# A change to a kernel

A Trainium2 kernel in Tile. Each change is traced through the code before it is run; then its result is given, and at the end why.

## The inputs

From the reference program:

~~~python
D_MODEL = 2048
BATCH = 1
SEQ = 256
DEPTH = 1
N_META = 16
HEAD_DIM = 64
RWKV_HEADS = 16
RWKV_WIDTH = RWKV_HEADS * HEAD_DIM
FOX_HEADS = 16
FOX_WIDTH = FOX_HEADS * HEAD_DIM
DECAY_LORA = 96
AAA_LORA = 96
GATE_LORA = 256
D_FF = -(-8 * D_MODEL // (3 * 256)) * 256
Q_BLOCK = 128
RMS_EPS = 1e-6
GN_EPS = 64e-5
ATTN_SCALE = HEAD_DIM ** -0.5
RWKV_SPLITS = (RWKV_WIDTH, 2 * RWKV_WIDTH, 3 * RWKV_WIDTH,
               3 * RWKV_WIDTH + DECAY_LORA, 3 * RWKV_WIDTH + DECAY_LORA + AAA_LORA)
RWKV_COLS = 3 * RWKV_WIDTH + DECAY_LORA + AAA_LORA + GATE_LORA
FOX_SPLITS = (FOX_WIDTH, 2 * FOX_WIDTH, 3 * FOX_WIDTH)
FOX_COLS = 3 * FOX_WIDTH + FOX_HEADS
N_IN = RWKV_COLS + FOX_COLS + 2 * D_MODEL
F32 = jnp.float32
HYENA_WIDTH = 1024
CONV_WIDTH = 3
FILTER_EMB_DIM = 33
FILTER_HIDDEN = 64
DECAY_TARGET = 1e-2
FAST_DECAY_PCT = 0.3
SLOW_DECAY_PCT = 1.5
DECAY_SHIFT = 0.05
N_HEADS = 8
QK_NOPE_DIM = 128
QK_ROPE_DIM = 64
V_HEAD_DIM = 128
Q_LORA_RANK = 512
def setup_inputs(seed=0):
    out = dict(first_inputs(seed))
    for name, value in second_inputs(seed + 1).items():
        if name != "x":
            out[name + "_2"] = value
    return out
def setup_inputs(seed=0):
    import zlib
    import numpy as np
    out = dict(_drawn_inputs(seed))
    spreads = {}
    factors = {'rwkv_w2': 4.346,
     'rwkv_a0': 2.86,
     'rwkv_k_k': 20.358,
     'rwkv_gn_b': 6.341,
     'fox_q_norm_g': 5.404,
     'fox_k_norm_g': 3.992,
     'hyena_conv_b_2': 3.141,
     'filt_b1_2': 3.743,
     'filt_b2_2': 3.249,
     'ffn_conv_b_2': 5.384,
     'rwkv_gn_w': 2.736,
     'q_norm_gain_2': 2.67}
    for name, (base, spread) in spreads.items():
        noise = np.random.default_rng([zlib.crc32(name.encode()), seed]).standard_normal(out[name].shape)
        drawn = base * np.exp(spread * noise) if base else spread * noise
        out[name] = __import__('jax').numpy.asarray(drawn.astype(out[name].dtype))
    for name, factor in factors.items():
        out[name] = (out[name] * factor).astype(out[name].dtype)
    return out
~~~

## The kernel

This version passes the check below. Parts that the changes do not touch are left out, as marked.

~~~python
import math
from contextlib import ExitStack
import numpy as np
import concourse.bacc as bacc
import concourse.bass as bass
import concourse.tile as tile
from concourse import mybir
from concourse.bass_utils import run_bass_kernel_spmd
F32 = mybir.dt.float32
F32R = mybir.dt.float32r
AF = mybir.ActivationFunctionType
ALU = mybir.AluOpType
AX = mybir.AxisListType
PSUM = bass.MemoryType.PSUM
P = 128
D = 2048
KT = D // P
S = 256
NM = 16
T = S + NM
PAD = 48
L = PAD + T
NC5 = L // 64
HID = 5632
HT = HID // P
C0 = math.exp(-0.5)
BIG = 1e30
PIECE = 8
ROOM = PIECE * (P + 16)
# ... lines 30 to 38 left out
    at, pos = {}, 0
    for n, w in names:
        at[n] = (pos, w)
        pos += w
    return at, pos
COLS, NCOLS = col_layout()
GATES_PER_PAIR = (2, 0, 2, 3, 3, 2, 2, 2, 0)
def in_order():
    out = [("wf", 0), ("ad", 0), ("gd", 0), ("gd", 1)]
    g = 0
    for j in range(9):
        if j < 8:
            out += [("k", j), ("v", j), ("r", j)]
        if j:
            out += [("fk", j - 1), ("fq", j - 1), ("fv", j - 1)]
        for _ in range(GATES_PER_PAIR[j]):
            out.append(("g", g))
            g += 1
    return out + [("g", i) for i in range(g, 32)]
def layout(names):
    at, pos = {}, 0
    for n, w in names:
        at[n] = (pos, w)
        pos += w
    return at, pos
CON, NCON = layout([("ident", 128), ("ones", 128), ("bo", 128), ("i64", 64), ("z30", 30), ("eps", 2)])
CRW, NCRW = layout([("gmask", 128), ("lev", 5 * 64), ("scan", L)])
CFX, NCFX = layout([("caus", 2 * T)])
CML, NCML = layout([("perm", 128), ("cos", S), ("sin", S)])
CHY, NCHY = layout([("dft", 2 * 512), ("idft", 4 * S)])
CFI, NCFI = layout([("zpos", S), ("win", 2 * 1024)])
def shape_constants():
    p = np.arange(P)
    half = p // 64
    def pack(at, n, **vs):
        c = np.zeros((P, n), np.float32)
        for k, v in vs.items():
            s, w = at[k]
            c[:, s : s + w] = np.asarray(v, np.float32).reshape(P, w)
        return c
    z30 = np.zeros((P, 30))
    z30[p, 14 + half] = 1.0
    con = pack(CON, NCON, ident=np.eye(P), ones=np.ones((P, P)),
               bo=half[:, None] == half[None, :], i64=np.concatenate([np.eye(64)] * 2), z30=z30,
               eps=np.tile([[1e-6, 64e-5]], (P, 1)))
# ... lines 84 to 88 left out
    sc = np.ones((P, L))
# ... lines 90 to 98 left out
    cml = pack(CML, NCML, perm=pm, cos=np.concatenate([co] * 4), sin=np.concatenate([-si, si] * 2))
# ... lines 100 to 122 left out
class Builder:
    def __init__(self, nc, tc, a, o, upto, ctx):
        self.nc, self.tc, self.a, self.o, self.upto, self.ctx = nc, tc, a, o, upto, ctx
        self.n = 0
        self.nbank = 0
        self.banks = "dabc"
        self.pending = {}
    def pool(self, ctx, name, bufs=1, space=None, side=None, reuse="tile"):
        kw = {"reuse_waits": reuse}
        if space is not None:
            kw["space"] = space
        if side is not None:
            kw["side"] = side
        return ctx.enter_context(self.tc.tile_pool(name=name, bufs=bufs, **kw))
    def tl(self, pool, shape, tag, dt=F32, bufs=None):
        self.n += 1
        kw = {} if bufs is None else {"bufs": bufs}
        return pool.tile(list(shape), dt, tag=tag, name=f"{tag}_{self.n}", **kw)
    def ps(self, tag, shape=(P, 512)):
        self.n += 1
        return self.psum[tag].tile([P, 512], F32, tag=tag, name=f"ps{tag}_{self.n}")
    def col(self, n, i=0):
        s, w = COLS[n]
        assert i < w
        return self.cols[:, s + i : s + i + 1]
    def con(self, n, rows=P):
        s, w = CON[n]
        return self.cons[:rows, s : s + w]
    def dump(self, name, ap):
        if name in self.o:
            self.nc.sync.dma_start(out=self.o[name], in_=ap)
    def split(self, src, hi, lo):
        self.nc.scalar.copy(hi, src)
        self.nc.vector.tensor_tensor(out=lo, in0=src, in1=hi.bitcast(F32), op=ALU.subtract)
    def weights(self, src, kt, pools=None, size=PIECE, tag="w", off=0, pitch=P):
        nc = self.nc
        praw, phi, plo = pools or (self.wraw, self.whi, self.wlo)
        w = self.tl(praw, [P, size, P], "wr")
        if pools:
            wh, wl = (self.tl(p, [P, size, P], tag + q, F32R) for p, q in ((phi, "h"), (plo, "l")))
        else:
            wh, wl = (self.tl(p, [P, ROOM], tag + q, F32R) for p, q in ((phi, "h"), (plo, "l")))
            at = 0 if pitch > P else off
            wh, wl = (x[:, at : at + size * pitch].rearrange("p (k c) -> p k c", k=size) for x in (wh, wl))
            wh, wl = (x[:, :, off - at : off - at + P] for x in (wh, wl))
        with self.tc.high_priority(offset=2000):
            nc.sync.dma_start(out=w[:, :kt], in_=src)
            self.split(w[:, :kt], wh[:, :kt], wl[:, :kt])
        return wh, wl
    def mm3(self, out, wh, wl, xh, xl, start, stop):
        nc = self.nc
        nc.tensor.matmul(out, lhsT=wh, rhs=xh, start=start, stop=False)
        nc.tensor.matmul(out, lhsT=wl, rhs=xh, start=False, stop=False)
        nc.tensor.matmul(out, lhsT=wh, rhs=xl, start=False, stop=stop)
    def stream(self, name, off=0, away=(), pitch=P):
        w = self.a[name]
        for i in range(w.shape[0]):
            o = off(i) if callable(off) else off
            wh, wl = self.weights(w[i], PIECE, off=(o + 16) % 64 if i in away else o, pitch=pitch)
            for k in range(PIECE):
                yield wh[:, k], wl[:, k]
    def dense(self, out, st, kt, xh, xl, tok):
        for k in range(kt):
            wh, wl = next(st)
            self.mm3(out, wh, wl, xh[:, k, tok], xl[:, k, tok], k == 0, k == kt - 1)
    def group(self, out, st, kt, xh, xl, toks, bring):
        for k in range(kt):
            bring(k)
            for ps, tok in zip(out, toks):
                wh, wl = next(st)
                self.mm3(ps, wh, wl, xh[:, k, tok], xl[:, k, tok], k == 0, k == kt - 1)
    def bank(self):
        self.nbank += 1
        return self.ps(self.banks[self.nbank % len(self.banks)])[:, :S]
    def gained(self, src, gain, hi, lo):
        self.last = self.nc.scalar.activation(out=hi, in_=src, func=AF.Copy, scale=gain)
        self.nc.vector.scalar_tensor_tensor(out=lo, in0=src, scalar=gain, in1=hi.bitcast(F32), op0=ALU.mult, op1=ALU.subtract)
    def sumsq(self, acc, src, first):
        nc = self.nc
        if first:
            nc.scalar.activation(out=acc, in_=src, func=AF.Square)
            return
        if id(acc) in self.pending:
            nc.gpsimd.tensor_tensor(out=acc, in0=acc, in1=self.pending[id(acc)], op=ALU.add)
        sq = self.tl(self.small, [P, S], "ssq", bufs=2)
        nc.scalar.activation(out=sq, in_=src, func=AF.Square)
        self.pending[id(acc)] = sq
    def total(self, acc, n=S):
        ps = self.ps("c")[:, :n]
        last = self.pending.pop(id(acc), None)
        self.nc.tensor.matmul(ps, lhsT=self.con("ones"), rhs=acc, start=True, stop=last is None)
        if last is not None:
            self.nc.tensor.matmul(ps, lhsT=self.con("ones"), rhs=last, start=False, stop=True)
        return ps
    def squares(self, out, src):
        nc = self.nc
        def add(a, b, n):
            nc.vector.tensor_tensor(out=out[:, a : a + n], in0=out[:, a : a + n], in1=out[:, b : b + n], op=ALU.add)
        for k in range(0, KT, 4):
            nc.scalar.activation(out=out[:, k : k + 4], in_=src[:, k : k + 4], func=AF.Square)
            if k:
                add(0, k, 4)
        add(0, 2, 2)
        add(0, 1, 1)
    def headsum(self, ps, w, src, n, pool=None):
        hi, lo = (self.tl(pool or self.small, [P, L if pool is None else n], t)[:, :n] for t in ("rs_r", "rs_q"))
        hi = hi.bitcast(F32R)
        lo = lo.bitcast(F32R)
        self.split(src, hi, lo)
        self.nc.tensor.matmul(ps, lhsT=w, rhs=hi, start=True, stop=False)
        self.nc.tensor.matmul(ps, lhsT=w, rhs=lo, start=False, stop=True)
    def warm_rsqrt(self, src):
        t = self.tl(self.small, [P, 1], "warm")
        self.nc.scalar.activation(out=t, in_=src, func=AF.Abs_reciprocal_sqrt)
    def rstd(self, out, ss, n, scale, eps, floor=None, pool=None, warm=None):
        nc = self.nc
        v = self.tl(pool or self.small, [P, L if pool is None else n], "rs_v")[:, :n]
        r = self.tl(pool or self.small, [P, L if pool is None else n], "rs_r")[:, :n]
        q = self.tl(pool or self.small, [P, L if pool is None else n], "rs_q")[:, :n]
        if floor is None:
            at = (1e-6, 64e-5).index(eps)
            nc.scalar.activation(out=r, in_=ss, func=AF.Abs_reciprocal_sqrt, scale=scale, bias=self.con("eps")[:, at : at + 1])
            nc.vector.tensor_scalar(out=v, in0=ss, scalar1=scale, scalar2=eps, op0=ALU.mult, op1=ALU.add)
        else:
            nc.vector.tensor_scalar(out=v, in0=ss, scalar1=floor, scalar2=None, op0=ALU.max)
            nc.scalar.activation(out=r, in_=v, func=AF.Abs_reciprocal_sqrt)
        nc.scalar.activation(out=q, in_=r, func=AF.Square)
        for x in (r, q) if warm is not None else ():
            nc.tensor.matmul(warm, lhsT=self.con("ones"), rhs=x, start=True, stop=True)
        nc.vector.scalar_tensor_tensor(out=q, in0=q, scalar=-0.5, in1=v, op0=ALU.mult, op1=ALU.mult)
        nc.vector.scalar_tensor_tensor(out=out, in0=q, scalar=1.5, in1=r, op0=ALU.add, op1=ALU.mult)
    def run(self):
# ... lines 255 to 260 left out
        self.wraw = self.pool(ctx, "wraw", 3)
        self.whi = self.pool(ctx, "whi", 3)
# ... lines 263 to 265 left out
        self.acc = self.tl(g, [P, S], "acc")
        real = slice(NM, T)
        al = slice(0, S)
        spill = nc.dram_tensor("spill_h", (P, KT, S), F32, kind="Internal").ap()
        spill2 = nc.dram_tensor("spill_h2", (P, KT, S), F32, kind="Internal").ap()
# ... lines 271 to 344 left out
    def residual(self, i, ps, gain, xh, xl):
        h = self.h[:, i]
        self.nc.vector.tensor_tensor(out=h, in0=ps, in1=h, op=ALU.add)
        self.sumsq(self.acc, h, i == 0)
        self.gained(h, self.col(gain, i), xh[:, i], xl[:, i])
# ... lines 350 to 376 left out
        nc, w, w2 = self.nc, self.pfx, self.pfx2
        ident = self.con("ident")
        kn = self.headnorm(self.proj("fk", j, 0), 0, w, w2, "fk", self.col("kg"))
        qn = self.headnorm(self.proj("fq", j, NM), NM, w, w2, "fq", self.qgs)
        ps = self.proj("fv", j, 0)
# ... lines 382 to 384 left out
        ps = self.ps("b").rearrange("p (c x) -> p c x", c=4)
# ... lines 386 to 422 left out
    def headnorm(self, ps, t0, w, w2, tag, gain):
# ... lines 424 to 429 left out
        ps = self.ps("b")[:, :n]
# ... lines 431 to 434 left out
        return zn
    def softmax(self, sc, mx, sign, w2):
        nc = self.nc
        sm = self.tl(w2, [P, 1], "smx_s")
        nc.scalar.activation(out=sc, in_=sc, func=AF.Exp, scale=sign, bias=mx, accum_out=sm)
        nc.vector.reciprocal(out=sm, in_=sm)
        nc.vector.tensor_scalar(out=sc, in0=sc, scalar1=sm, scalar2=None, op0=ALU.mult)
    def phase_merge(self, pa, mh, ml, filters):
        nc, a = self.nc, self.a
        al = slice(0, S)
        w = self.pool(pa, "pmgy")
        w2 = self.pool(pa, "pmg", 2)
        ys = []
        for n, sp in (("ya", self.sp_ya), ("yb", self.sp_yb)):
            yh, yl = (self.tl(w, [P, 8, S], n + q, F32R) for q in "hl")
            ys.append((sp, yh, yl))
        for j, k in ((0, 2), (2, 2), (4, 2), (6, 2)):
            for sp, yh, yl in ys:
                y = self.tl(w, [P, 2, S], "yraw", bufs=2)
                with self.tc.high_priority(offset=1500):
                    nc.gpsimd.dma_start(out=y, in_=sp[j : j + k].rearrange("j p s -> p j s"))
                    self.split(y, yh[:, j : j + k], yl[:, j : j + k])
        st = self.stream("w_ab", 48)
        self.banks = "dac"
        for i in range(KT):
# ... lines 460 to 465 left out
            for q in range(2):
                ps = self.bank()
                self.dense(ps, st, 8, *ys[q][1:], al)
                nc.vector.scalar_tensor_tensor(out=g[:, q], in0=g[:, q], scalar=1.0, in1=ps, op0=ALU.add, op1=ALU.mult)
            m = self.tl(w2, [P, S], "merged")
# ... lines 471 to 477 left out
    def phase_glu(self, xh, xl, hh, hl):
        nc, a = self.nc, self.a
        al = slice(0, S)
        R = self.R[:, :S]
        with ExitStack() as c:
            w2 = self.pool(c, "pglu", 2)
            st = self.stream("w_gu", 48, (2, 6))
            for i in range(HT):
                ps = self.bank()
                self.dense(ps, st, KT, xh, xl, al)
                g = self.tl(w2, [P, S], "glu_g")
                nc.vector.tensor_tensor(out=g, in0=ps, in1=R, op=ALU.mult)
                nc.scalar.activation(out=g, in_=g, func=AF.Silu)
                ps = self.bank()
                self.dense(ps, st, KT, xh, xl, al)
                u = self.tl(w2, [P, S], "glu_u")
                nc.vector.tensor_tensor(out=u, in0=ps, in1=R, op=ALU.mult)
                nc.vector.tensor_tensor(out=u, in0=u, in1=g, op=ALU.mult)
                self.split(u, hh[:, i], hl[:, i])
    def conv3(self, ps, taps, bias, R, w2, tag):
        nc = self.nc
        p = self.tl(w2, [P, S + 2], "conv_p")
        nc.gpsimd.memset(p[:, 0:1], 0.0)
        nc.gpsimd.memset(p[:, S + 1 : S + 2], 0.0)
        nc.vector.tensor_tensor(out=p[:, 1 : S + 1], in0=ps, in1=R, op=ALU.mult)
        c = self.tl(w2, [P, S], tag, bufs=4 if tag == "hx0" else None)
        nc.vector.tensor_scalar(out=c, in0=p[:, 1 : S + 1], scalar1=taps[1], scalar2=bias, op0=ALU.mult, op1=ALU.add)
        nc.vector.scalar_tensor_tensor(out=c, in0=p[:, 0:S], scalar=taps[0], in1=c, op0=ALU.mult, op1=ALU.add)
        nc.vector.scalar_tensor_tensor(out=c, in0=p[:, 2 : S + 2], scalar=taps[2], in1=c, op0=ALU.mult, op1=ALU.add)
        return c
    def phase_mix(self, xh, xl, ys, rs):
        nc, a = self.nc, self.a
        al = slice(0, S)
        R = self.R[:, :S]
        with ExitStack() as c:
# ... lines 513 to 515 left out
            self.transforms(w, ((self.dh, self.dl, 0), (self.ih, self.il, 1024)))
            cml = self.tl(w, [P, NCML], "cml")
            nc.scalar.dma_start(out=cml, in_=a["cml"])
            cm = lambda n: cml[:, CML[n][0] : CML[n][0] + CML[n][1]]
            win2 = self.stream("w_in2", 48)
            def inproj():
                ps = self.ps("d")[:, :S]
                self.dense(ps, win2, KT, xh, xl, al)
                return ps
            def rope(out, src):
                ps = self.ps("c")[:, :S]
                nc.tensor.matmul(ps, lhsT=cm("perm"), rhs=src, start=True, stop=True)
                t = self.tl(w, [P, S], "rope_t")
                nc.vector.tensor_tensor(out=t, in0=ps, in1=cm("sin"), op=ALU.mult)
                nc.vector.tensor_tensor(out=out, in0=src, in1=cm("cos"), op=ALU.mult)
                nc.vector.tensor_tensor(out=out, in0=out, in1=t, op=ALU.add)
            accq, rq, acck = (self.tl(w, [P, S], n) for n in ("rope_t", "rq", "acch"))
            cqh, cql = (self.tl(w, [P, 4, S], n, F32R) for n in ("hyh", "hyl"))
            for i in range(4):
                t = self.tl(w2, [P, S], "yy")
                nc.vector.tensor_tensor(out=t, in0=inproj(), in1=R, op=ALU.mult)
                self.sumsq(accq, t, i == 0)
                self.gained(t, self.col("qng", i), cqh[:, i], cql[:, i])
            self.rstd(rq, self.total(accq), S, 1.0 / 512, 1e-6)
            nc.vector.tensor_scalar(out=rq, in0=rq, scalar1=192 ** -0.5, scalar2=None, op0=ALU.mult)
            ckv = self.tl(w2, [P, 2, S], "hu")
            for i in range(2):
                nc.vector.tensor_tensor(out=ckv[:, i], in0=inproj(), in1=R, op=ALU.mult)
                self.sumsq(acck, ckv[:, i], i == 0)
            self.rstd(acck, self.total(acck), S, 1.0 / 256, 1e-6)
            kvh, kvl = (self.tl(w, [P, 2, S], n, F32R) for n in ("huh", "hul"))
            for i in range(2):
                nc.vector.scalar_tensor_tensor(out=ckv[:, i], in0=ckv[:, i], scalar=self.col("kvg", i), in1=acck, op0=ALU.mult, op1=ALU.mult)
            self.split(ckv, kvh, kvl)
            kp = self.tl(w, [P, S], "mqp")
            kr = self.tl(w, [P, S], "kr")
            nc.vector.tensor_tensor(out=kp, in0=inproj(), in1=R, op=ALU.mult)
            rope(kr, kp)
            qn, kn, qr = (self.tl(w, [P, n, S], t) for n, t in ((8, "mqn"), (8, "mkn"), (4, "mqr")))
            vt = self.tl(w, [P, 2, 1024], "mvt")
            wq = self.stream("w_q2")
            for i in range(12):
                j, q = divmod(i, 3)
                ps = self.ps("b" if i % 2 else "a")[:, :S]
                self.dense(ps, wq, 4, cqh, cql, al)
                qp = self.tl(w, [P, S], "mqp") if q == 2 else qn[:, 2 * j + q]
                nc.vector.tensor_tensor(out=qp, in0=ps, in1=rq, op=ALU.mult)
                if q == 2:
                    rope(qr[:, j], qp)
            wk = self.stream("w_k2")
            for i in range(8):
                ps = self.ps("b" if i % 2 else "a")[:, :S]
                self.dense(ps, wk, 2, kvh, kvl, al)
                nc.scalar.copy(kn[:, i], ps)
            for q in range(2):
                wh, wl = self.weights(a["w_v2"][q], PIECE)
                wh, wl = (x.rearrange("p (k x) c -> p k (x c)", k=2) for x in (wh, wl))
                for b in range(2):
                    ps = self.ps("b" if b else "a")
                    bs = slice(128 * b, 128 * b + 128)
                    for k in range(2):
                        nc.tensor.matmul(ps, lhsT=kvh[:, k, bs], rhs=wh[:, k], start=k == 0, stop=False)
                        nc.tensor.matmul(ps, lhsT=kvl[:, k, bs], rhs=wh[:, k], start=False, stop=False)
                        nc.tensor.matmul(ps, lhsT=kvh[:, k, bs], rhs=wl[:, k], start=False, stop=k == 1)
                    nc.scalar.copy(vt[:, b, 512 * q : 512 * q + 512], ps)
            acca = self.tl(w, [P, S], "rq")
            acch = self.tl(w, [P, S], "acch")
            hyena = self.hyena(w, w2, inproj, ys, acch)
            for h in range(8):
                hs = slice(64 * (h % 2), 64 * (h % 2) + 64)
                ps = self.ps("a").rearrange("p (b x) -> p b x", b=2)
                for b in range(2):
                    bs = slice(128 * b, 128 * b + 128)
                    nc.tensor.matmul(ps[:, b], lhsT=qn[:, h, bs], rhs=kn[:, h], start=True, stop=False)
                    nc.tensor.matmul(ps[:, b], lhsT=qr[hs, h // 2, bs], rhs=kr[hs], start=False, stop=True)
                mx, sm = (self.tl(w2, [P, 2], n) for n in ("mmx", "msm"))
                nc.vector.tensor_reduce(out=mx, in_=ps, axis=AX.X, op=ALU.max, negate=True)
                sc = self.tl(w2, [P, 2, S], "msc")
                for b in range(2):
                    nc.scalar.activation(out=sc[:, b], in_=ps[:, b], func=AF.Exp, bias=mx[:, b : b + 1], accum_out=sm[:, b : b + 1])
                nc.vector.reciprocal(out=sm, in_=sm)
                pT = self.ps("a").rearrange("p (s b x) -> p s b x", s=2, b=2)
                for b in range(2):
                    nc.vector.tensor_scalar(out=sc[:, b], in0=sc[:, b], scalar1=sm[:, b : b + 1], scalar2=None, op0=ALU.mult)
                    for s_ in range(2):
                        nc.tensor.transpose(pT[:, s_, b], sc[:, b, 128 * s_ : 128 * s_ + 128], self.con("ident"))
                pt = self.tl(w, [P, NCML], "cml")[:, : 4 * P].rearrange("p (s b x) -> p s b x", s=2, b=2)
                nc.scalar.copy(pt, pT)
                ps = self.ps("a")[:, :S]
                for s_ in range(2):
                    nc.tensor.matmul(ps, lhsT=vt[:, s_, 128 * h : 128 * h + 128], rhs=pt[:, s_], start=s_ == 0, stop=s_ == 1)
                y = self.tl(w2, [P, S], "yy")
                nc.scalar.copy(y, ps)
                self.sumsq(acca, y, h == 0)
                self.gained(y, self.col("aog", h), ys[2][:, h], ys[3][:, h])
                hyena(h)
            self.rstd(rs[1], self.total(acca), S, 1.0 / 1024, 1e-6)
            self.rstd(rs[0], self.total(acch), S, 1.0 / 1024, 1e-6)
    def transforms(self, w, jobs):
        for hi, lo, at in jobs:
            raw = self.tl(w, [P, 5 * S], "fspec")[:, :1024]
            self.nc.scalar.dma_start(out=raw, in_=self.a["chy"][:, at : at + 1024])
            self.split(raw, hi, lo)
    def filters(self, c):
        nc, a = self.nc, self.a
        self.spec = nc.dram_tensor("spill_spec", (4, P, 5, S), F32, kind="Internal").ap()
        w = self.pool(c, "pfl", side="right")
        w2 = self.pool(c, "pfl2", 2, side="right")
# ... lines 624 to 627 left out
        nc.scalar.dma_start(out=cfi, in_=a["cfi"])
        fw = self.tl(w, [64, 64 + 64 + 2048], "fw")
        nc.scalar.dma_start(out=fw, in_=a["filt"])
        win = cfi[:, S:].rearrange("p (b c) -> p b c", b=2)
        def sine(ps, bias, freq, tag):
            x, k = (self.tl(w, [64, S], tag + n) for n in "xk")
            nc.vector.tensor_scalar(out=x, in0=ps, scalar1=bias[:64], scalar2=freq[:64], op0=ALU.add, op1=ALU.mult)
            nc.vector.tensor_scalar(out=k, in0=x, scalar1=1.0 / (2.0 * math.pi), scalar2=12582912.0, op0=ALU.mult, op1=ALU.add)
            nc.vector.tensor_scalar(out=k, in0=k, scalar1=12582912.0, scalar2=None, op0=ALU.subtract)
            rest = 2.0 * math.pi
            for bits in (8, 19, 40):
                part = float(np.float32(math.floor(rest * 2.0 ** (bits - 3) + 0.5) / 2.0 ** (bits - 3)))
                rest -= part
                nc.vector.scalar_tensor_tensor(out=x, in0=k, scalar=-part, in1=x, op0=ALU.mult, op1=ALU.add)
            nc.vector.tensor_scalar(out=x, in0=x, scalar1=3.1415925, scalar2=-3.1415925, op0=ALU.min, op1=ALU.max)
            nc.scalar.activation(out=x, in_=x, func=AF.Sin)
            return x
        yield
        ps = self.ps("b")[:64, :S]
        nc.tensor.matmul(ps, lhsT=fw[:33, 0:64], rhs=cfi[:33, 0:S], start=True, stop=True)
        h1 = sine(ps, self.col("f_b1"), self.col("f_f1"), "s1")
        ps = self.ps("b")[:64, :S]
        nc.tensor.matmul(ps, lhsT=fw[:, 64:128], rhs=h1, start=True, stop=True)
        yield
        h2 = sine(ps, self.col("f_b2"), self.col("f_f2"), "s2")
        yield
        for quarter in range(4):
            cs = slice(256 * quarter, 256 * quarter + 256)
            parts = [[self.tl(w, [P, 2, S], f"fl{n}{q}", F32R) for q in "hl"] for n in "sd"]
            for b in range(2):
                fb = []
                for q in range(2):
                    ps = self.ps("b")[:, :S]
                    at = 128 + 1024 * q + 256 * quarter
                    nc.tensor.matmul(ps, lhsT=h2[:, 128 * b : 128 * b + 128], rhs=fw[:, at : at + 256], start=True, stop=True)
                    t = self.tl(w2, [P, S], f"fwin{q}")
                    nc.vector.tensor_tensor(out=t, in0=ps, in1=win[:, b, cs], op=ALU.mult)
                    if b == 0 and q == 1:
                        nc.gpsimd.memset(t[0:1], 0.0)
                    fb.append(t)
                for n, op in enumerate((ALU.add, ALU.subtract)):
                    t = self.tl(w2, [P, S], "fsum")
                    nc.vector.tensor_tensor(out=t, in0=fb[0], in1=fb[1], op=op)
                    self.split(t, parts[n][0][:, b], parts[n][1][:, b])
            yield
            sp = self.tl(w, [P, 5 * S], "fspec").rearrange("p (o c) -> p o c", o=5)
            for n, q, o in ((0, 0, 0), (0, 1, 1), (1, 2, 2), (1, 3, 3), (0, 2, 4)):
                ps = self.ps("b")[:, :S]
                for b in range(2):
                    fs = slice(128 * q, 128 * q + 128)
                    self.mm3(ps, dh[:, b, fs], dl[:, b, fs], parts[n][0][:, b], parts[n][1][:, b], b == 0, b == 1)
                if o < 4:
                    nc.scalar.copy(sp[:, o], ps)
                else:
                    nc.vector.tensor_copy(sp[:, 4], sp[:, 0])
                    nc.vector.tensor_copy(sp[0:1, 4], ps[0:1])
                if o == 1:
                    yield
            nc.gpsimd.memset(sp[0:1, 2], 0.0)
            nc.scalar.dma_start(out=self.spec[quarter], in_=sp)
            yield
        self.banks = "dabc"
    def hyena(self, w, w2, inproj, ys, acc):
        nc = self.nc
        R = self.R[:, :S]
# ... lines 693 to 695 left out
        def conv(kind, j, tag):
            i = 8 * kind + j
            taps = [self.col("cw", 24 * t + i) for t in range(3)]
            return self.conv3(inproj(), taps, self.col("cb", i), R, w2, tag)
        def step(j):
            q = j % 2
            if q == 0:
                st["u"] = self.tl(w2, [P, 2, S], "hu")
                st["uh"], st["ul"] = (self.tl(w, [P, 2, S], n, F32R) for n in ("huh", "hul"))
            u = st["u"][:, q]
            c1 = conv(1, j, "hc")
# ... lines 707 to 709 left out
            for b in range(2):
                nc.tensor.transpose(ps[:, b], u[:, 128 * b : 128 * b + 128], self.con("ident"))
            cs = slice(128 * q, 128 * q + 128)
            self.split(ps, st["uh"][:, :, cs], st["ul"][:, :, cs])
            st[q] = conv(0, j, "hx0")
            if q == 0:
                return
            sp = self.tl(w, [P, 5 * S], "fspec").rearrange("p (o c) -> p o c", o=5)
            nc.scalar.dma_start(out=sp, in_=self.spec[j // 2])
            yh, yl = (self.tl(w, [P, 4, S], n, F32R) for n in ("hyh", "hyl"))
            for f in range(2):
                us = []
# ... lines 722 to 752 left out
        al = slice(0, S)
# ... lines 754 to 770 left out
        def bring(i):
            h = self.h[:, i]
            with self.tc.issue_after(added[i - 2].ins) if i > 1 else ExitStack():
                nc.vector.scalar_tensor_tensor(out=mix[:, i], in0=mix[:, i], scalar=self.col("post", i), in1=rm, op0=ALU.mult, op1=ALU.mult)
            added.append(nc.vector.tensor_tensor(out=h, in0=h, in1=mix[:, i], op=ALU.add))
            self.gained(h, self.col("ffn", i), xh[:, i], xl[:, i])
        return bring, mix
    def phase_conv_glu(self, xh, xl, hh, hl, bring, mix, spill, pf):
        nc, a = self.nc, self.a
        al = slice(0, S)
        R = self.R[:, :S]
        with ExitStack() as c:
# ... lines 783 to 794 left out
            def block():
                if first:
                    return first.pop(0)
                ps = self.bank()
                self.dense(ps, st, KT, xh, xl, al)
                return ps
            for i in range(HT):
# ... lines 802 to 808 left out
                self.split(u, hh[:, i], hl[:, i])
    def phase_last(self, pg, hh, hl, spill):
        nc, a = self.nc, self.a
        w = self.pool(pg, "pl")
# ... lines 813 to 820 left out
        def turn(q):
            b, c = q % 2, q // 2
            ps = self.ps("bc"[b])
            for i in range(4):
                nc.tensor.transpose(ps[:, P * i : P * i + P], h[:, 4 * c + i, P * b : P * b + P], self.con("ident"))
            nc.scalar.copy(hT[:, b, 512 * c : 512 * c + 512], ps)
# ... lines 827 to 864 left out
            def bring(k):
                if k % 2 == 0:
                    with self.tc.high_priority(offset=2000):
                        nc.sync.dma_start(out=xt[:, k : k + 2], in_=a["xT"][:, k : k + 2])
                self.gained(xt[:, k], self.col("n1", k), self.xh[:, k], self.xl[:, k])
                sq = self.tl(p1, [P, T], "sq", bufs=2) if k else acc
                nc.gpsimd.tensor_tensor(out=sq, in0=xt[:, k], in1=xt[:, k], op=ALU.mult)
                if k:
                    nc.gpsimd.tensor_tensor(out=acc, in0=acc, in1=sq, op=ALU.add)
# ... lines 874 to 892 left out
    def proj(self, kind, j, t0):
        assert next(self.order) == (kind, j)
        ps = self.ps("d")[:, : T - t0]
        self.dense(ps, self.win, KT, self.xh, self.xl, slice(t0, T))
        return ps
    def lerp(self, ps, mu, t0, t1, out):
        nc = self.nc
        p = self.tl(self.prw2, [P, T + 2], "p")
        d = self.tl(self.prw, [P, T], "lerp_d")
        if t0 == 0:
            nc.gpsimd.memset(p[:, 0:1], 0.0)
        nc.vector.tensor_tensor(out=p[:, 1 + t0 : 1 + T], in0=ps, in1=self.R[:, t0:T], op=ALU.mult)
        n = T - t1
        nc.vector.tensor_tensor(out=d[:, :n], in0=p[:, t1:T], in1=p[:, t1 + 1 : T + 1], op=ALU.subtract)
        nc.vector.scalar_tensor_tensor(out=out, in0=d[:, :n], scalar=mu, in1=p[:, t1 + 1 : T + 1],
                                       op0=ALU.mult, op1=ALU.add)
    def phase_heads(self):
        nc, a = self.nc, self.a
        dr = lambda n, k: nc.dram_tensor(n, (k, P, S), F32, kind="Internal").ap()
# ... lines 912 to 969 left out
    def gate(self):
        nc, i = self.nc, self.ngate
        self.ngate += 1
        ps = self.proj("g", i, NM)
        t = self.acc
        nc.vector.tensor_tensor(out=t, in0=ps, in1=self.R[:, NM:], op=ALU.mult)
        nc.scalar.activation(out=t, in_=t, func=AF.Tanh, scale=0.5)
        nc.scalar.dma_start(out=self.sp_g[i], in_=t)
    def rwkv_pair(self, j, w):
        nc, a, per = self.nc, self.a, self.per[j % 2]
        w2 = self.prw2
# ... lines 981 to 1000 left out
        ps = self.ps("b")[:, :L]
        self.headsum(ps, self.bo, sq, L)
        kk = self.tl(w, [P, L], "kk")
        self.rstd(kk, ps, L, 1.0, 0.0, floor=1e-24)
# ... lines 1005 to 1018 left out
        ps = self.ps("b")[:, :S]
# ... lines 1020 to 1040 left out
        bs = self.tl(w, [P, NC5, P], "bs")
# ... lines 1042 to 1046 left out
        ps = self.ps("a").rearrange("p (c x) -> p c x", c=4)
# ... lines 1048 to 1057 left out
        def level(i, c0=0):
            m = self.tl(w, [P, NC5, 64], "lm")
            nc.gpsimd.tensor_tensor(out=m[:, c0:], in0=lt[:, c0:], in1=lev[:, i].unsqueeze(1).broadcast_to([P, NC5 - c0, 64]), op=ALU.mult)
            return m
# ... lines 1062 to 1093 left out
        ps = self.ps("a")[:, :P].rearrange("p (c t) -> p c t", c=4)
# ... lines 1095 to 1101 left out
        ps = self.ps("a")[:, :P].rearrange("p (c t) -> p c t", c=4)
# ... lines 1103 to 1141 left out
        ps = self.ps("c")[:, :S]
# ... lines 1143 to 1146 left out
        ps = self.ps("c")[:, :S]
# ... lines 1148 to 1152 left out
        nc.vector.tensor_tensor(out=yc, in0=yc, in1=bv, op=ALU.add)
        lh, ll = self.weights(a["lora"][j][:, 2:4], 2, (self.psm,) * 3, 2, "g")
        ps = self.ps("c")[:, :S]
        for i in range(2):
            self.mm3(ps, lh[:, i], ll[:, i], self.gdh[:, i], self.gdl[:, i], i == 0, i == 1)
        nc.vector.tensor_tensor(out=yc, in0=yc, in1=ps, op=ALU.mult)
        nc.scalar.dma_start(out=self.sp_ya[j], in_=yc)
def tiles_of(w):
    k, m = w.shape
    return np.ascontiguousarray(w.reshape(k // P, P, m // P, P).transpose(2, 1, 0, 3))
def stream_of(blocks):
    return np.ascontiguousarray(blocks.reshape(-1, PIECE, P, P).transpose(0, 2, 1, 3))
def blocks_of(w):
    k, m = w.shape
    return w.reshape(k // P, P, m // P, P).transpose(2, 0, 1, 3)
def padcols(w, before, after):
    return np.pad(w, ((0, 0), (before, after)))
def host(i):
    f = lambda n: np.asarray(i[n])
    out = dict(shape_constants())
    side = lambda b, n: np.concatenate([stream_of(b[:n].swapaxes(0, 1)), stream_of(b[n:])], 0)
    x = np.concatenate([f("meta_tokens"), f("x")[0]], 0)
    out["xT"] = np.ascontiguousarray(x.T.reshape(KT, P, T).transpose(1, 0, 2))
    w = f("w_in")[0]
    r, k, v = w[:, :1024], w[:, 1024:2048], w[:, 2048:3072]
# ... lines 1178 to 1180 left out
    blk = lambda m, j: m[:, P * j : P * j + P]
    parts = {"wf": np.concatenate([padcols(fl, 0, 16), wd], 1), "ad": padcols(ad, 0, 32), "gd": gd, "k": k, "v": v,
             "r": r, "fk": fk, "fq": fq, "fv": fv}
    for j in range(16):
        parts["ga", j], parts["gb", j] = blk(ga, j), blk(gb, j)
    order = [blk(parts[n], j) if n != "g" else parts["gb" if j % 2 else "ga", j // 2] for n, j in in_order()]
    w = blocks_of(np.concatenate(order, 1))
    out["w_in"] = side(w, 4)
    w2 = np.pad(f("rwkv_w2")[0], ((32, 0), (0, 0)))
    a2 = np.pad(f("rwkv_a2")[0], ((0, 32), (0, 0)))
    out["lora"] = tiles_of(np.concatenate([w2, a2, f("rwkv_g2")[0]], 0))
    plain = lambda m: stream_of(blocks_of(m))
    pairs = lambda m: blocks_of(m).reshape(2, HT, KT, P, P).swapaxes(0, 1).reshape(-1, KT, P, P)
    out["w_ab"] = plain(np.concatenate([f("w_branch_a")[0], f("w_branch_b")[0]], 0))
    out["w_o"] = plain(f("w_o")[0])
    out["w_gu"] = stream_of(pairs(f("w_gate_up")[0]))
    out["w_down"] = plain(f("w_down")[0])
    w = f("w_in_2")[0]
    x0, x1, vv = w[:, :1024], w[:, 1024:2048], w[:, 2048:3072]
    kpe = w[:, 3840:]
    order = [w[:, 3072:3840], kpe, kpe]
    for j in range(8):
        order += [blk(x1, j), blk(vv, j), blk(x0, j)]
    out["w_in2"] = plain(np.concatenate(order, 1))
    uq = f("w_uq_2")[0].reshape(512, 8, 192)
    order = []
    for j in range(4):
        order += [uq[:, 2 * j, :128], uq[:, 2 * j + 1, :128], uq[:, 2 * j, 128:], uq[:, 2 * j + 1, 128:]]
    out["w_q2"] = plain(np.concatenate(order, 1))
    ukv = f("w_ukv_2")[0].reshape(256, 8, 256)
    out["w_k2"] = plain(ukv[:, :, :128].reshape(256, 1024))
    out["w_v2"] = np.ascontiguousarray(ukv[:, :, 128:].reshape(2, P, 2, 512).transpose(2, 1, 0, 3)).reshape(2, P, 8, P)
    out["w_out2"] = plain(f("w_out_2")[0])
    out["w_up2"] = side(pairs(f("w_up_2")[0]), 6)
    w = f("w_down_2")[0].reshape(HT // 2, 2, P, 4, 512).transpose(3, 0, 2, 1, 4)
    out["w_down2"] = np.ascontiguousarray(w).reshape(-1, P, PIECE, P)
    out["rows"] = np.ascontiguousarray(f("post_ffn_gain_2"))
    w1 = np.pad(f("filt_w1_2")[0], ((0, 31), (0, 0)))
    out["filt"] = np.ascontiguousarray(np.concatenate([w1, f("filt_w2_2")[0], f("filt_w3_2")[0]], 1))
    cols = np.zeros((P, NCOLS), np.float32)
    def put(n, v, at=0):
        s, wd_ = COLS[n]
        v = np.asarray(v, np.float32)
        v = v.reshape(-1, P).T
        cols[:, s + at : s + at + v.shape[1]] = v
    mu = f("rwkv_mu")[0]
    put("n1", f("norm1_g")[0]); put("n2", f("norm2_g")[0]); put("pre", f("pre_mix_gain_2")[0])
# ... lines 1228 to 1232 left out
    put("qg", np.tile(f("fox_q_norm_g")[0], 2)); put("kg", np.tile(f("fox_k_norm_g")[0], 2))
# ... lines 1234 to 1239 left out
    put("hog", f("hyena_out_gain_2")[0]); put("aog", f("attn_out_gain_2")[0])
    fw = f("ffn_conv_w_2")[0]
    for t in range(3):
        put("fcw", fw[t], HT * t)
    put("fcb", f("ffn_conv_b_2")[0])
    for n, m in (("f_b1", "filt_b1_2"), ("f_f1", "filt_freq1_2"), ("f_b2", "filt_b2_2"), ("f_f2", "filt_freq2_2")):
        put(n, np.pad(f(m)[0], (0, 64)))
    out["cols"] = cols
    return out
NAMES = ["xT", "con", "crw", "cfx", "cml", "chy", "cfi", "cols", "w_in", "lora", "w_ab", "w_o", "w_gu", "w_down",
         "w_in2", "w_q2", "w_k2", "w_v2", "filt", "w_out2", "w_up2", "w_down2", "rows"]
def kernel(**inputs):
    arrays = host(inputs)
    nc = bacc.Bacc("TRN2", target_bir_lowering=False, num_devices=1)
    a = {n: nc.dram_tensor(f"{n}_dram", arrays[n].shape, F32, kind="ExternalInput").ap() for n in NAMES}
    o = {"out": nc.dram_tensor("out_0_dram", (2, P, D), F32, kind="ExternalOutput").ap()}
    with tile.TileContext(nc, schedule_with_timeline_sim=True) as tc:
        with ExitStack() as ctx:
            Builder(nc, tc, a, o, None, ctx).run()
    if not nc.is_finalized():
        nc.finalize()
    r = run_bass_kernel_spmd(nc, [{f"{n}_dram": arrays[n] for n in NAMES}], core_ids=[0])
    y = np.asarray(r.results[0]["out_0_dram"])
    return y.reshape(1, S, D)
~~~

## The check

Each version is built for the chip and then run in the instruction-level simulator with its race detector on. The run must end, and the outputs must be finite and agree with the reference within bounds. A version can fail by a data race, a semaphore race, a deadlock, NaN or inf, wrong values, a read of memory that it has not written, or a refusal by the build. The simulator fills memory that was never written with NaN and refuses most reads of bytes that still belong to an earlier tile. Tile gives a tile its slot at its first write; tiles of one tag take their slots in the order in which the code first writes them, while other ready work may be reordered; a deadlock over slots is found when the kernel is built. The race detector takes semaphore waits and drains, with what follows from them, as order. Queue order serves between TensorE's matmuls and transposes, except in the row-tile case below; on another engine it does not order a compute instruction's write after an earlier compute instruction's read, whatever the distance. It also counts as data races, when nothing orders them, two engines on one PSUM bank and 32-partition quadrant, reads included; two matmuls from different row tiles of one tiling mode into one bank and quadrant; and two Pool instructions in which different Q7 cores both read or both write the same 16 partitions, the cores being counted from each operand's start partition. A wait on an engine's compute instruction covers its earlier compute instructions. Most reads of SBUF or PSUM bytes last written under another tensor's name are refused, padding included.

## Change 1, to the kernel above

~~~diff
--- before.py
+++ after.py
@@ -500,7 +500,7 @@
         nc.gpsimd.memset(p[:, 0:1], 0.0)
         nc.gpsimd.memset(p[:, S + 1 : S + 2], 0.0)
         nc.vector.tensor_tensor(out=p[:, 1 : S + 1], in0=ps, in1=R, op=ALU.mult)
-        c = self.tl(w2, [P, S], tag, bufs=4 if tag == "hx0" else None)
+        c = self.tl(w2, [P, S], tag, bufs=3 if tag == "hx0" else None)
         nc.vector.tensor_scalar(out=c, in0=p[:, 1 : S + 1], scalar1=taps[1], scalar2=bias, op0=ALU.mult, op1=ALU.add)
         nc.vector.scalar_tensor_tensor(out=c, in0=p[:, 0:S], scalar=taps[0], in1=c, op0=ALU.mult, op1=ALU.add)
         nc.vector.scalar_tensor_tensor(out=c, in0=p[:, 2 : S + 2], scalar=taps[2], in1=c, op0=ALU.mult, op1=ALU.add)
@@ -530,7 +530,7 @@
                 nc.vector.tensor_tensor(out=out, in0=src, in1=cm("cos"), op=ALU.mult)
                 nc.vector.tensor_tensor(out=out, in0=out, in1=t, op=ALU.add)
             accq, rq, acck = (self.tl(w, [P, S], n) for n in ("rope_t", "rq", "acch"))
-            cqh, cql = (self.tl(w, [P, 4, S], n, F32R) for n in ("hyh", "hyl"))
+            cqh, cql = (self.tl(w, [P, 4, S], n, F32R) for n in ("cqh", "cql"))
             for i in range(4):
                 t = self.tl(w2, [P, S], "yy")
                 nc.vector.tensor_tensor(out=t, in0=inproj(), in1=R, op=ALU.mult)
@@ -543,30 +543,42 @@
                 nc.vector.tensor_tensor(out=ckv[:, i], in0=inproj(), in1=R, op=ALU.mult)
                 self.sumsq(acck, ckv[:, i], i == 0)
             self.rstd(acck, self.total(acck), S, 1.0 / 256, 1e-6)
-            kvh, kvl = (self.tl(w, [P, 2, S], n, F32R) for n in ("huh", "hul"))
+            kvh, kvl = (self.tl(w, [P, 2, S], n, F32R) for n in ("kvh", "kvl"))
             for i in range(2):
                 nc.vector.scalar_tensor_tensor(out=ckv[:, i], in0=ckv[:, i], scalar=self.col("kvg", i), in1=acck, op0=ALU.mult, op1=ALU.mult)
             self.split(ckv, kvh, kvl)
             kp = self.tl(w, [P, S], "mqp")
-            kr = self.tl(w, [P, S], "kr")
+            kr = self.tl(w2, [P, S], "yy")
             nc.vector.tensor_tensor(out=kp, in0=inproj(), in1=R, op=ALU.mult)
             rope(kr, kp)
-            qn, kn, qr = (self.tl(w, [P, n, S], t) for n, t in ((8, "mqn"), (8, "mkn"), (4, "mqr")))
+            krh, krl = (self.tl(w, [P, S], n, F32R) for n in ("krh", "krl"))
+            self.split(kr, krh, krl)
             vt = self.tl(w, [P, 2, 1024], "mvt")
-            wq = self.stream("w_q2")
-            for i in range(12):
-                j, q = divmod(i, 3)
-                ps = self.ps("b" if i % 2 else "a")[:, :S]
-                self.dense(ps, wq, 4, cqh, cql, al)
-                qp = self.tl(w, [P, S], "mqp") if q == 2 else qn[:, 2 * j + q]
-                nc.vector.tensor_tensor(out=qp, in0=ps, in1=rq, op=ALU.mult)
-                if q == 2:
-                    rope(qr[:, j], qp)
-            wk = self.stream("w_k2")
-            for i in range(8):
-                ps = self.ps("b" if i % 2 else "a")[:, :S]
-                self.dense(ps, wk, 2, kvh, kvl, al)
-                nc.scalar.copy(kn[:, i], ps)
+            def pair(j):
+                qk = [[self.tl(w, [P, 2, S], n + q, F32R) for q in "hl"] for n in ("mq", "mk")]
+                rr = [self.tl(w, [P, S], "mr" + q, F32R) for q in "hl"]
+                wh, wl = self.weights(a["w_qk"][2 * j], PIECE)
+                for i in range(3):
+                    if i == 2:
+                        wh, wl = self.weights(a["w_qk"][2 * j + 1], PIECE)
+                    ps = self.ps("b" if i % 2 else "a")[:, :S]
+                    for k in range(4):
+                        self.mm3(ps, wh[:, 4 * (i % 2) + k], wl[:, 4 * (i % 2) + k], cqh[:, k], cql[:, k], k == 0, k == 3)
+                    qp = self.tl(w, [P, S], "mqp")
+                    nc.vector.tensor_tensor(out=qp, in0=ps, in1=rq, op=ALU.mult)
+                    if i < 2:
+                        self.split(qp, *(x[:, i] for x in qk[0]))
+                    else:
+                        out = self.tl(w2, [P, S], "yy")
+                        rope(out, qp)
+                        self.split(out, *rr)
+                for i in range(2):
+                    ps = self.ps("a" if i % 2 else "b")[:, :S]
+                    for k in range(2):
+                        self.mm3(ps, wh[:, 4 + 2 * i + k], wl[:, 4 + 2 * i + k], kvh[:, k], kvl[:, k], k == 0, k == 1)
+                    self.split(ps, *(x[:, i] for x in qk[1]))
+                return qk, rr
+            heads = pair(0)
             for q in range(2):
                 wh, wl = self.weights(a["w_v2"][q], PIECE)
                 wh, wl = (x.rearrange("p (k x) c -> p k (x c)", k=2) for x in (wh, wl))
@@ -578,7 +590,7 @@
                         nc.tensor.matmul(ps, lhsT=kvl[:, k, bs], rhs=wh[:, k], start=False, stop=False)
                         nc.tensor.matmul(ps, lhsT=kvh[:, k, bs], rhs=wl[:, k], start=False, stop=k == 1)
                     nc.scalar.copy(vt[:, b, 512 * q : 512 * q + 512], ps)
-            acca = self.tl(w, [P, S], "rq")
+            acca = self.acc
             acch = self.tl(w, [P, S], "acch")
             hyena = self.hyena(w, w2, inproj, ys, acch)
             for h in range(8):
@@ -586,11 +598,12 @@
                 ps = self.ps("a").rearrange("p (b x) -> p b x", b=2)
                 for b in range(2):
                     bs = slice(128 * b, 128 * b + 128)
-                    nc.tensor.matmul(ps[:, b], lhsT=qn[:, h, bs], rhs=kn[:, h], start=True, stop=False)
-                    nc.tensor.matmul(ps[:, b], lhsT=qr[hs, h // 2, bs], rhs=kr[hs], start=False, stop=True)
+                    (qs, ks), rr = heads
+                    self.mm3(ps[:, b], *(x[:, h % 2, bs] for x in qs), *(x[:, h % 2] for x in ks), True, False)
+                    self.mm3(ps[:, b], *(x[hs, bs] for x in rr), krh[hs], krl[hs], False, True)
                 mx, sm = (self.tl(w2, [P, 2], n) for n in ("mmx", "msm"))
                 nc.vector.tensor_reduce(out=mx, in_=ps, axis=AX.X, op=ALU.max, negate=True)
-                sc = self.tl(w2, [P, 2, S], "msc")
+                sc = self.tl(w, [P, 2, S], "msc")
                 for b in range(2):
                     nc.scalar.activation(out=sc[:, b], in_=ps[:, b], func=AF.Exp, bias=mx[:, b : b + 1], accum_out=sm[:, b : b + 1])
                 nc.vector.reciprocal(out=sm, in_=sm)
@@ -599,7 +612,7 @@
                     nc.vector.tensor_scalar(out=sc[:, b], in0=sc[:, b], scalar1=sm[:, b : b + 1], scalar2=None, op0=ALU.mult)
                     for s_ in range(2):
                         nc.tensor.transpose(pT[:, s_, b], sc[:, b, 128 * s_ : 128 * s_ + 128], self.con("ident"))
-                pt = self.tl(w, [P, NCML], "cml")[:, : 4 * P].rearrange("p (s b x) -> p s b x", s=2, b=2)
+                pt = sc.rearrange("p s (b x) -> p s b x", b=2)
                 nc.scalar.copy(pt, pT)
                 ps = self.ps("a")[:, :S]
                 for s_ in range(2):
@@ -608,6 +621,8 @@
                 nc.scalar.copy(y, ps)
                 self.sumsq(acca, y, h == 0)
                 self.gained(y, self.col("aog", h), ys[2][:, h], ys[3][:, h])
+                if h in (1, 3, 5):
+                    heads = pair(h // 2 + 1)
                 hyena(h)
             self.rstd(rs[1], self.total(acca), S, 1.0 / 1024, 1e-6)
             self.rstd(rs[0], self.total(acch), S, 1.0 / 1024, 1e-6)
@@ -650,6 +665,12 @@
         nc.tensor.matmul(ps, lhsT=fw[:, 64:128], rhs=h1, start=True, stop=True)
         yield
         h2 = sine(ps, self.col("f_b2"), self.col("f_f2"), "s2")
+        h2h, h2l = (self.tl(w, [64, S], n, F32R) for n in ("h2h", "h2l"))
+        self.split(h2, h2h, h2l)
+        foh, fol = (self.tl(w, [64, 2048], n, F32R) for n in ("foh", "fol"))
+        for q in range(2):
+            fs = slice(1024 * q, 1024 * q + 1024)
+            self.split(fw[:, 128 + 1024 * q : 1152 + 1024 * q], foh[:, fs], fol[:, fs])
         yield
         for quarter in range(4):
             cs = slice(256 * quarter, 256 * quarter + 256)
@@ -658,8 +679,9 @@
                 fb = []
                 for q in range(2):
                     ps = self.ps("b")[:, :S]
-                    at = 128 + 1024 * q + 256 * quarter
-                    nc.tensor.matmul(ps, lhsT=h2[:, 128 * b : 128 * b + 128], rhs=fw[:, at : at + 256], start=True, stop=True)
+                    at = 1024 * q + 256 * quarter
+                    bs = slice(128 * b, 128 * b + 128)
+                    self.mm3(ps, h2h[:, bs], h2l[:, bs], foh[:, at : at + 256], fol[:, at : at + 256], True, True)
                     t = self.tl(w2, [P, S], f"fwin{q}")
                     nc.vector.tensor_tensor(out=t, in0=ps, in1=win[:, b, cs], op=ALU.mult)
                     if b == 0 and q == 1:
@@ -1203,12 +1225,13 @@
         order += [blk(x1, j), blk(vv, j), blk(x0, j)]
     out["w_in2"] = plain(np.concatenate(order, 1))
     uq = f("w_uq_2")[0].reshape(512, 8, 192)
+    ukv = f("w_ukv_2")[0].reshape(256, 8, 256)
     order = []
     for j in range(4):
-        order += [uq[:, 2 * j, :128], uq[:, 2 * j + 1, :128], uq[:, 2 * j, 128:], uq[:, 2 * j + 1, 128:]]
-    out["w_q2"] = plain(np.concatenate(order, 1))
-    ukv = f("w_ukv_2")[0].reshape(256, 8, 256)
-    out["w_k2"] = plain(ukv[:, :, :128].reshape(256, 1024))
+        q = blocks_of(np.concatenate([uq[:, 2 * j, :128], uq[:, 2 * j + 1, :128], uq[:, 2 * j, 128:], uq[:, 2 * j + 1, 128:]], 1))
+        kn = blocks_of(np.concatenate([ukv[:, 2 * j, :128], ukv[:, 2 * j + 1, :128]], 1))
+        order += [q.reshape(-1, P, P), kn.reshape(-1, P, P)]
+    out["w_qk"] = stream_of(np.concatenate(order, 0))
     out["w_v2"] = np.ascontiguousarray(ukv[:, :, 128:].reshape(2, P, 2, 512).transpose(2, 1, 0, 3)).reshape(2, P, 8, P)
     out["w_out2"] = plain(f("w_out_2")[0])
     out["w_up2"] = side(pairs(f("w_up_2")[0]), 6)
@@ -1247,7 +1270,7 @@
     out["cols"] = cols
     return out
 NAMES = ["xT", "con", "crw", "cfx", "cml", "chy", "cfi", "cols", "w_in", "lora", "w_ab", "w_o", "w_gu", "w_down",
-         "w_in2", "w_q2", "w_k2", "w_v2", "filt", "w_out2", "w_up2", "w_down2", "rows"]
+         "w_in2", "w_qk", "w_v2", "filt", "w_out2", "w_up2", "w_down2", "rows"]
 def kernel(**inputs):
     arrays = host(inputs)
     nc = bacc.Bacc("TRN2", target_bir_lowering=False, num_devices=1)
~~~

### Trace

1. The diff in order.
- `conv3`: tag "hx0" falls from 4 slots to 3.
- `cqh, cql`: own tags (2 x 4 KiB), no longer "hyh"/"hyl".
- `kvh, kvl`: own tags (2 x 2 KiB), no longer "huh"/"hul".
- `kr` moves to w2 "yy"; `krh, krl` are added in F32R.
- `qn, kn, qr` are removed; `pair(j)` builds two heads at a time under "mqh/mql/mkh/mkl/mrh/mrl", using banks a, b and c.
- `acca` becomes `self.acc`.
- Scores become `mm3`; "msc" moves to pool w with one slot; `pt` becomes a view of `sc`.
- `heads = pair(h // 2 + 1)` runs at h = 1, 3, 5.
- `filters`: `h2h, h2l, foh, fol` are added and a plain matmul becomes `mm3`.
- Host: "w_qk" replaces "w_q2" and "w_k2"; `NAMES` follows.

2. "hx0" with three slots: can a first write wait for ever? Step j writes `st[q] = conv(0, j, "hx0")`. Odd j then goes on to load `self.spec[j // 2]` and finish the pair. j=0 takes slot 0, j=1 slot 1, j=2 slot 2; j=3 needs slot 0, whose tile belongs to the pair of j=0,1. The final reads are in left-out lines. On the printed structure (`if q == 0: return`, then the pair's spectra), that pair is worked on in step 1, before step 3, so two live tiles suffice. The hidden part is not guessed at.

3. Packing of "w_qk". For each j, q has 128+128+64+64 = 384 columns and K = 512, so `blocks_of` gives (3, 4, P, P): 12 blocks, column-major by output. kn has 256 columns and K = 256: (2, 2, P, P), 4 blocks. The total is 16, two pieces of 8; over four j, 8 pieces. Piece 2j holds q0 k0..3 at 0..3 and q1 at 4..7. Piece 2j+1 holds the rotary block at 0..3, kn0 at 4..5 and kn1 at 6..7.
`wh[:, 4 * (i % 2) + k]`: i=0 reads 0..3, i=1 reads 4..7, and i=2 reloads and reads 0..3. `wh[:, 4 + 2 * i + k]`: i=0 reads 4,5; i=1 reads 6,7. Every index agrees. `ukv` is now defined before the loop and is still in scope for "w_v2". For j=3 the pieces are 6 and 7, the last ones.

4. Weight slots: `pair` draws from the three "wh" slots between calls to `inproj`. Does the `win2` generator hold a half-read piece then? Each `inproj` takes KT=16 blocks, exactly two pieces, and the generator fetches a third only on the next `next`. So nothing is held across `pair`, which itself holds one piece at a time.

5. Which heads does each trip use? h=0,1 use pair 0. At h=1, `pair(1)` is called after that trip's scores; h=2,3 use it. h=3 calls pair 2, h=5 calls pair 3, and h=7 calls none. Within a pair, `x[:, h % 2, bs]` picks the head, and `rr[hs]` with hs at 64*(h%2) picks its half, since the rotary block is the even head's 64 columns followed by the odd head's. `krh[hs]` is duplicated in both halves by `order = [..., kpe, kpe]`. The single-slot "mqh" of pair 1 first writes after the scores of h=1 have released pair 0, and those scores come earlier in code and depend on nothing in pair 1.

6. Lifetime of operands that must now last. `rq` is read in every `pair`, up to h=5. The old code reused tag "rq" for `acca`, which would have collided; `acca = self.acc` removes that. `cm("perm")`, `cm("sin")` and `cm("cos")` are read by `rope` until h=5. The old `pt` took the "cml" slot; now `pt = sc.rearrange(...)` does not. `cqh` and `kvh` would have shared "hyh" and "huh" with `step`; their new tags keep them apart. Among the printed lines no later tile takes any of these tags.

7. `self.acc`: could a stale entry in `self.pending` be added? At h=0 `sumsq` returns after the Square; at h=1 it looks up `id(acc)`. `residual` left an entry earlier under the same id. `total` pops it; the call that forms the later R is in left-out lines. Forming that sum without `total` would miss its last square, so the printed design needs the pop. At the end `total(acca)` adds the final square. Its tile is [P, S], as needed.

8. `pt` in place over `sc`. The four transposes read `sc` into `pT`; then `nc.scalar.copy(pt, pT)` overwrites. Tile orders this copy after the transposes through `pT` and through the read of `sc`. pT[:, s_, b, x] lands at sc[:, s_, 128b+x], so `pt[:, s_]` is contiguous with 256 queries. The shapes match `ps` [P, 256]. With one slot, the next h's Exp waits for the value matmuls, which come earlier.

9. PSUM for the scores. For each b, six matmuls: start on the first, stop on the last. The b=1 start clears bits on the whole bank, as the Trainium skill says of PSUM zero regions, but group b=0 has finished and its data stay. The 64-row matmuls use one row position within one h; the others use 128 rows, a different tiling mode. At the next h a new tile follows, and a reused bank waits for its readers. `split(ps, ...)` reads a bank from ScalarE and then VectorE; the subtraction needs `hi`, so the two are ordered.

10. Filters. `fw` columns 128..1151 and 1152..2175 go to `foh` 0..1023 and 1024..2047. `at = 1024*q + 256*quarter` peaks at 1792, plus 256 = 2048. All operands have 64 rows, and lhsT has 128 columns. `mm3(..., True, True)` starts on its first matmul and stops on its third. The F32R tiles are written by `split`.

11. Small tags. "yy" has two slots; `kr` is dead after its split, and `out` after the split into `rr`. "mqp" and "rope_t" are consumed before their next use; `accq` ends at its `total`.

12. Space. In the mix phase, removals are 8+8+4+1 KiB, one "msc" (2 KiB) and one "hx0" (1 KiB): 24 KiB. Additions are 8+4+2+8+2: 24 KiB, so no growth. The filter pool grows by 18 KiB; the total beside it stands in left-out lines and cannot be formed.

13. Weighing: no printed line leads to a fault. The riskiest new access is the late read of `rq`, `cml` and `cqh` inside `pair` at h=5; it is closed by the new tags, by `acca = self.acc` and by `pt` as a view of `sc`. What remains uncertain is room for the filter tiles and the unseen end of `step`. The forecast is that the check is passed.

Verdict before the run: it passes the check (chance of passing: 78 in 100).

### Result

The version passed the check. It also gave the right result on a Trainium2 chip.

## Why change 1 passed

A near version deadlocked:

~~~text
DeadlockException: Deadlock detected!
Tile fspec_3743_23169 (needed by I-23170, InstDMACopy from kernel.py::740) is waiting for a slot of tag 'fspec' of pool 'pmx' (bufs=1); all of that tag's slots are held by fspec_3623_22469.
Tile cml_3529_21898 (needed by I-21899, InstTensorCopy from kernel.py::616) is waiting for a slot of tag 'cml' of pool 'pmx' (bufs=1); all of that tag's slots are held by cml_3409_21224.
Tile mkh_3574_22164 (needed by I-22245, InstTensorCopy from kernel.py::155) is waiting for a slot of tag 'mkh' of pool 'pmx' (bufs=1); all of that tag's slots are held by mkh_3492_21734.
[cut]
~~~

From that version to this one:

~~~diff
--- before.py
+++ after.py
@@ -613,5 +613,5 @@
                     for s_ in range(2):
                         nc.tensor.transpose(pT[:, s_, b], sc[:, b, 128 * s_ : 128 * s_ + 128], self.con("ident"))
-                pt = self.tl(w, [P, NCML], "cml")[:, : 4 * P].rearrange("p (s b x) -> p s b x", s=2, b=2)
+                pt = sc.rearrange("p s (b x) -> p s b x", b=2)
                 nc.scalar.copy(pt, pT)
                 ps = self.ps("a")[:, :S]
~~~

The easiest place to break was the probability transpose's evacuation. After change 1 `pair` calls `rope` at h = 1, 3 and 5, and `rope` reads `cm("perm")`, `cm("sin")` and `cm("cos")` from the one-slot tile "cml". The passing version writes `pt = sc.rearrange("p s (b x) -> p s b x", b=2)`, so no later tile asks for that slot. `nc.scalar.copy(pt, pT)` follows the four transposes that read `sc`, and each `pt[:, s_]` is 256 contiguous columns.

The near version kept `pt = self.tl(w, [P, NCML], "cml")`. At h = 0 that tile is written before `pair(1)` reads the constants, and those reads, later in code, still name the first "cml" tile. That tile can be released only after the last `rope`, at h = 5, while `pt` at h = 0 needs its slot first. The message lists "cml" of pool 'pmx' with bufs=1 as held, next to waits for "mkh" and "fspec". Those two likely queue up behind it: the only differing line is the `pt` line. In the kernel before the change all `rope` calls precede the head loop, which protected the same line. The rule, one slot per tile until its last reader, comes from the code and the message.

The trace in hindsight. The forecast was right. Step 6 decided it: `cml` is read by `rope` until h=5, and `pt` no longer takes its slot. In step 9 the 64-row matmuls do keep one row position within one h and the others do use 128 rows; the heads alternate between 0 and 64, and order within one bank there rests on the new tile waiting for the old one's readers, which the step does state. Step 2 rested on left-out lines of `step`, step 7 on left-out calls, step 12 on an unseen total; the pass settles that three "hx0" slots and the filter tiles suffice.

To carry over. When a change moves reads of a tile into a later loop, check every later tile of the same one-slot tag: if it is first written before the last moved read, and that read depends on that write or on work behind it, the build deadlocks.
